# A change to a kernel

A Trainium2 kernel in raw Bass. Each change is traced through the code before it is run; then its result is given, and at the end why.

## The inputs

From the reference program:

~~~python
D_MODEL = 1024
BATCH = 1
SEQ = 512
DEPTH = 2
DEC_BATCH = 8
DEC_SEQ = 16
PAST_LEN = 512
CHUNK = 64
N_EVEN = (DEPTH + 1) // 2
N_ODD = DEPTH // 2
HEAD_DIM = 64
MIX_WIDTH = D_MODEL
FOX_WIDTH = MIX_WIDTH // 2
FOX_HEADS = FOX_WIDTH // HEAD_DIM
RW_WIDTH = MIX_WIDTH - FOX_WIDTH
RW_HEADS = RW_WIDTH // HEAD_DIM
W_LORA = 64
A_LORA = 64
G_LORA = 128
FOX_COLS = 3 * FOX_WIDTH + FOX_HEADS
RW_OFF_W = 3 * RW_WIDTH
RW_OFF_A = RW_OFF_W + W_LORA
RW_OFF_G = RW_OFF_A + A_LORA
RW_COLS = RW_OFF_G + G_LORA
EVEN_IN = FOX_COLS + RW_COLS
Q_BLOCK = 128
GM_CHUNK = 128
GM_GROUPS = 8
GM_WIDTH = D_MODEL
GM_GDIM = GM_WIDTH // GM_GROUPS
D_FF = 2816
FFN_RES_SCALE = 0.5
RMS_EPS = 1e-6
LN_EPS = 1e-5
GN_EPS = 64e-5
kernel_name = 'fox_rwkv7_gmlp_streaming_step'
~~~

The reference program's inputs, by name, type and shape:

~~~text
x_prompt: float32 [1, 512, 1024]
x_sample: float32 [8, 16, 1024]
cache_fox_k: float32 [1, 8, 512, 8, 64]
cache_fox_v: float32 [1, 8, 512, 8, 64]
cache_fox_logf: float32 [1, 8, 512, 8]
state_rwkv: float32 [1, 8, 8, 64, 64]
state_rwkv_shift: float32 [1, 8, 1, 1792]
norm_g: float32 [2, 6, 1024]
ffn_w_in: float32 [2, 2, 1024, 5632]
ffn_w_out: float32 [2, 2, 2816, 1024]
even_w_in: float32 [1, 1024, 3336]
fox_bf: float32 [1, 8]
rw_mu: float32 [1, 1792]
rw_w0: float32 [1, 512]
rw_w2: float32 [1, 64, 512]
rw_a0: float32 [1, 512]
rw_a2: float32 [1, 64, 512]
rw_g2: float32 [1, 128, 512]
rw_kk: float32 [1, 512]
rw_ka: float32 [1, 512]
rw_rk: float32 [1, 8, 64]
rw_ln_g: float32 [1, 512]
rw_ln_b: float32 [1, 512]
even_w_out: float32 [1, 1024, 1024]
gm_w_in: float32 [1, 1024, 2048]
gm_ln_g: float32 [1, 1024]
gm_ln_b: float32 [1, 1024]
gm_w_s: float32 [1, 8, 128, 128]
gm_b_s: float32 [1, 8, 128]
gm_w_out: float32 [1, 1024, 1024]
~~~

## The kernel

This version passes the check below. Parts that the changes do not touch are left out, as marked.

~~~python
import math
from contextlib import ExitStack
import concourse.bass as bass
from concourse import mybir
F32 = mybir.dt.float32
F32R = mybir.dt.float32r
ALU = mybir.AluOpType
ACT = mybir.ActivationFunctionType
AX = mybir.AxisListType.X
P = 128
D = 1024
KD = D // P
SEQ = 512
NSEQ, NEW = 8, 16
TT = SEQ // P + NSEQ * NEW // P
TOK = TT * P
# ... lines 17 to 20 left out
OUT_N = D // 512
FOXH, HEAD = 8, 64
# ... lines 23 to 27 left out
EVEN_BANKS = (4, 5, 6, 7, 0)
ODD_BANKS = (1, 2, 3, 4, 5)
# ... lines 30 to 43 left out
RW_DVE = {
    "first": """
        thrk pad kkr+ sig_g+ e+ scan+ ka+ kmod+ floor+ rbar+ khat+ p_end+ kk+ abar+ kka+ bhat+ bonus+ gb0+ gb1+ q_first+ q_unit+
    """.split(),
    "prompt": """
        gk0 gk1 lo-- kkr+ sig_g+ tn2 qn2 e+ scan+ yc- tn3 qn3 ka+ kmod+ tn4 qn4 rbar+ khat+ floor+
        tn5 qn5 p_end+ qn6 yn- kk+ abar+ kka+ bhat+ u0 bonus+ gb0+ sadd0 s0 gb1+ u1 q_first+ q_unit+
# ... lines 51 to 58 stand in the diff
    "first": """
        tanh_w+ tanh_g+ kk_sq+ sig_w+ sig_a+ ts0 ts1 p+ p_inv+ gate+ ts2 ts3 log+ inverse+
    """.split(),
    "prompt": """
        tanh_w+ tanh_g+ t_first hi-- b_tok k_tok v_tok a_tok y1a2 y1b2 sig_w+ G y1a3 y1b3 sig_a+
        kk_sq+ gate+ y1a4 y1b4 y_sq- p+ p_inv+ y1a5 y1b5 log+ y_log- y1a6 y1b6 y_inverse- inverse+ W
        u0 y_affine- u1 yt0 yt1
# ... lines 66 to 72 stand in the diff
    "first": """
        lora_wa+ lora_g+ ts0 ts1 norm+ ts2 ts3 bonus+ gram_b+
    """.split(),
    "prompt": """
        q_turn gram_k turn_b turn_k turn_v turn_a y1a2 y1b2 lora_wa+ tn2 qn2 G lora_g+ y1a3 y1b3
        mean- tn3 qn3 y1a4 y1b4 tn4 qn4 y1a5 y1b5 norm+ var- tn5 qn5 y1a6 y1b6 KV0 KV1 qn6 U W bonus+
        WS0 YB0 gram_b+ BU0 YA0 WS1 YB1 BU1 YA1
# ... lines 80 to 86 stand in the diff
    "first": """
        rk+ lt2+
    """.split(),
# ... lines 90 to 107 left out
def before(stage, what):
    total = 0
    for name, counts in STAGES.items():
        if name == stage:
            return total
        total += counts[what]
    raise KeyError(stage)
def build(nc, io):
    ctx = ExitStack()
    with ctx:
        def sb(name, shape, dt=F32):
            return ctx.enter_context(nc.sbuf_tensor(name, shape, dt))
        def sem(name):
            return ctx.enter_context(nc.semaphore(name))
        x = sb("x", [P, TT, D])
        y = sb("y", [P, TT, D])
        act_hi = sb("act_hi", [P, KD, TOK], F32R)
        act_lo = sb("act_lo", [P, KD, TOK], F32R)
# ... lines 126 to 128 left out
        with ExitStack() as states:
            state_raw, streams_state = (states.enter_context(nc.sbuf_tensor(n, [P, 4, NSEQ, HEAD], F32))
# ... lines 131 to 157 left out
        with ExitStack() as even:
            def eb(name, shape, dt=F32):
                return even.enter_context(nc.sbuf_tensor(name, shape, dt))
# ... lines 161 to 164 left out
            with ExitStack() as fox:
                def fb(name, shape, dt=F32):
                    return fox.enter_context(nc.sbuf_tensor(name, shape, dt))
# ... lines 168 to 184 left out
            with ExitStack() as wkv:
                def wb(name, shape, dt=F32):
                    return wkv.enter_context(nc.sbuf_tensor(name, shape, dt))
                rw_const = wb("rw_const", [P, RWC_N - 2 * 512])
                lora_wa, lora_g = wb("lora_wa", [P, 512]), wb("lora_g", [P, 512])
                tanh_w, sig_g = wb("tanh_w", [P, P]), wb("sig_g", [P, P])
# ... lines 191 to 200 stand in the diff
                return odd.enter_context(nc.sbuf_tensor(name, shape, F32))
            u_cols = ob("u_cols", [P, KD, TOK])
            ws, ws_t = ob("ws", [P, KD, P]), ob("ws_t", [P, KD, P])
            ws_new, ws_new_t = ob("ws_new", [P, KD, P]), ob("ws_new_t", [P, KD, P])
# ... lines 205 to 228 left out
        two_heads, eye, stream_rows = (rwc[n] for n in ("two_heads", "eye", "stream_rows"))
# ... lines 230 to 242 left out
        b_tok, k_tok, v_tok, a_tok = (xn_buf[:, 512 * i:512 * i + 512] for i in range(4))
        raw0, raw1 = (pair_raw[i][:, :, :].rearrange("p k c -> p (k c)") for i in range(2))
        G, u_tok, bT, kT = raw0[:, 0:512], raw0[:, 512:1024], raw1[:, 0:512], raw1[:, 512:1024]
        u_state, y_state = t0, t1
        rwflat = rw[:, :, :].rearrange("p i c -> p (i c)")
        state_out = rwflat[:, 0:2048].rearrange("p (j s k) -> p j s k", j=4, s=NSEQ)
        spread_u, spread_v = (rwflat[:, 4096 + 2048 * i:6144 + 2048 * i].rearrange("p (h s v) -> p h s v", h=8, s=4)
                              for i in range(2))
        ps = ctx.enter_context(nc.psum_tensor("ps", [P, 8, 512], F32))
# ... lines 252 to 260 left out
        s_row_raw = [sem("row_raw0"), sem("row_raw1")]
        s_row_hi = sem("row_hi_written")
        s_row_lo = sem("row_lo_written")
        s_row_mm = sem("row_products")
        s_out = sem("outputs_summed")
        s_evict = sem("outputs_read")
# ... lines 267 to 278 left out
        s_store, s_rsp = sem("y_stored"), sem("prompt_state_stored")
# ... lines 280 to 289 left out
        s_rwd, s_rwa, s_rwe, s_rwp = (sem(f"rw_{n}_steps") for n in ("dve", "act", "pe", "pool"))
# ... lines 291 to 295 left out
        s_early, s_ub, s_ug, s_gu = (sem(n) for n in ("early_rows_loaded", "u_times_bias", "u_times_gain", "gain_part"))
# ... lines 297 to 314 left out
        def sp_pair(sp, n, src_of):
            for c in range(2):
                sp.wait_ge(s_pair_lo[c], n + 1)
                sp.dma_start(pair_raw[c][:, :, :], src_of(c)).then_inc(s_pair_raw[c], 16)
# ... lines 319 to 328 stand in the diff
            act.activation(pair_hi[c][:, :, :], pair_raw[c][:, :, :], ACT.Copy).then_inc(s_pair_hi[c], 1)
        def dve_split_pair(dve, c, n):
# ... lines 331 to 333 left out
        def ring(base):
            return 2 if base == before("even_in", 1) else RING
        def act_split_row(act, i, base, half_base):
            n = ring(base)
            raw = early(i, base)
# ... lines 339 to 348 stand in the diff
        def dve_split_row(dve, i, base):
            n = ring(base)
            dve.wait_ge(s_row_hi, base + i + 1)
            raw = early(i, base)
            if raw is None:
                raw = row_raw[i % 2][:, :]
            dve.tensor_tensor(row_lo[i % n][:, :], raw, row_hi[i % n][:, :].bitcast(F32),
                              ALU.subtract).then_inc(s_row_lo, 1)
# ... lines 357 to 386 left out
        def split_ahead(eng, split, n):
            for c in range(2):
                split(eng, c, n)
        def row_products(pe, kt, base, left_hi, left_lo, g, k, t):
            i, bank = g * kt + k, (ODD_BANKS if g % 2 else EVEN_BANKS)[t]
            n = ring(base)
            for w, a in ((row_hi, left_hi), (row_hi, left_lo), (row_lo, left_hi)):
                mm = pe.matmul(ps[:, bank, :], a[:, k, t * P:(t + 1) * P], w[i % n][:, :],
                               start=(k == 0 and w is row_hi and a is left_hi),
                               stop=(k == kt - 1 and w is row_lo))
            if t == TT - 1:
                mm.then_inc(s_row_mm, 1)
            elif k == kt - 1:
                mm.then_inc(s_out, 1)
# ... lines 401 to 409 stand in the diff
                    for t in range(TT):
                        if k == 0 and g % 2 == 0 and t == 0:
                            pe.wait_ge(s_evict, (group_base + g) * TT + 1)
                        if k == 0 and g == 0 and t == TT - 1 and pairs_read is not None:
                            for h in range(2):
                                pe.wait_ge(s_pair_read[h], pairs_read)
                        if k == 0 and g % 2 == 1 and t == 3:
                            pe.wait_ge(s_evict, (group_base + g - 1) * TT + 3)
                        products(g, k, t)
                if by_row < kt:
                    for t in range(TT):
                        for k in range(by_row, kt):
                            if t == 0:
                                pe.wait_ge(s_row_lo, base + g * kt + k + 3)
                            if t >= 2 and k == by_row + 4 and m < NORMS:
                                if t == 2:
                                    pe.wait_ge(s_evict, (group_base + g) * TT + 1)
                                pe_turn(pe, m, t - 2)
                            products(g, k, t)
        def wait_output(eng, g, t, kt, base, group_base):
            if t < TT - 1:
                eng.wait_ge(s_out, (group_base + g) * (TT - 1) + t + 1)
            else:
                eng.wait_ge(s_row_mm, base + (g + 1) * kt)
        def splits_and_outputs(kt, groups, split, evict, last=True, first=0):
# ... lines 435 to 445 left out
        LOAD_AHEAD, SPLIT_AHEAD = 8, 4
        def first_pair_of(stage, c=0):
            n = before(stage, 0) + c * FF_K
            if stage == "even_in":
                src = lambda half: ew_in[:, :, half * P:(half + 1) * P]
            elif stage == "gm_in":
                src = lambda half: gm_in.rearrange("(k p) n -> p k n", p=P)[:, :, half * P:(half + 1) * P]
            else:
                f = int(stage[-1])
                w_in = io["ffn_w_in"][f // 2, f % 2].rearrange("(k p) n -> p k n", p=P)
                src = lambda half: w_in[:, :, c * FF_K * P + half * D_FF:c * FF_K * P + half * D_FF + P]
            return lambda sp: sp_pair(sp, n, src)
# ... lines 458 to 469 left out
        def pe_ffn(pe, f, m, m_next):
            for c in range(FF_CHUNKS):
                n0, r0, _, g0 = ffn_counts(f"ffn{f}", c)
# ... lines 473 to 483 left out
        def act_ffn(act, f, m):
            for c in range(FF_CHUNKS):
                n0, r0, h0, g0 = ffn_counts(f"ffn{f}", c)
# ... lines 487 to 508 left out
        def dve_ffn(dve, f):
            for c in range(FF_CHUNKS):
                n0, r0, h0, g0 = ffn_counts(f"ffn{f}", c)
# ... lines 512 to 534 left out
                def evict(g, t):
                    wait_output(dve, g, t, FF_K, r0, g0)
                    bank = (ODD_BANKS if g % 2 else EVEN_BANKS)[t]
                    dst = y[:, t, g * 512:(g + 1) * 512]
                    if c == 0:
                        dve.tensor_copy(dst, ps[:, bank, :]).then_inc(s_evict, 1)
                    else:
                        dve.wait_ge(s_evict, g0 * TT + 1)
                        dve.tensor_tensor(dst, dst, ps[:, bank, :], ALU.add).then_inc(s_evict, 1)
# ... lines 544 to 546 left out
        def act_norm_halves(act, m, groups):
            act.activation(warm[:, :], eps[:, 0:1], ACT.Sqrt)
            first = 10 * (m - 1)
            for t in range(TT):
                act.wait_ge(s_evict, (groups - 2) * TT + t + 2)
                if first + t:
                    act.wait_ge(s_sq[0], first + t)
                act.activation(squares[0][:, 0:512], y[:, t, 0:512], ACT.Square,
                               accum_out=stat[:, 0, t:t + 1]).then_inc(s_sq[0], 1)
# ... lines 556 to 583 left out
        def act_norm(act, m, scale, groups):
            first = 10 * (m - 1)
# ... lines 586 to 672 left out
        def sp_norm_gains(sp, m):
            layer, i = divmod(m, 3)
            if m:
                pl, pi = divmod(m - 1, 3)
                if m > 1:
                    sp.wait_ge(s_yg[0], 5 * (m - 1))
                    sp.wait_ge(s_yg[1], 5 * (m - 1))
                sp.dma_start(g_post[:, :], io["norm_g"][pl, 2 * pi + 1:2 * pi + 2, :].broadcast_to([P, D]))\
                  .then_inc(s_gpost, 16)
            if m < NORMS:
                if m:
                    sp.wait_ge(s_xn, 5 * m)
                sp.dma_start(g_pre[:, :], io["norm_g"][layer, 2 * i:2 * i + 1, :].broadcast_to([P, D]))\
                  .then_inc(s_gpre, 16)
# ... lines 687 to 1061 left out
        def pe_streams(pe):
# ... lines 1063 to 1087 left out
            def scores(b):
# ... lines 1089 to 1097 left out
                pe.matmul(ps[:, 5, 0:P], sel_all[:, b, :], c_all[:, SEQ:TOK], start=False, stop=False,
                          skip_group_check=True)
                pe.matmul(ps[:, 5, 0:P], ident[:, :], new_mask[:, b, :], start=False, stop=True,
                          skip_group_check=True).then_inc(s_sc2, 1)
# ... lines 1102 to 1226 left out
        def pool_streams(pool):
# ... lines 1228 to 1231 left out
            for h in range(2):
                rows = slice(64 * h, 64 * h + 64)
# ... lines 1234 to 1247 left out
        def head(j, h):
            return slice(P * j + HEAD * h, P * j + HEAD * h + HEAD)
        def part(n):
            return slice(HEAD * n, HEAD * n + HEAD)
# ... lines 1252 to 1257 left out
        def centred(X):
            return (t6, t7) if X == LAST else (yc, ysq)
# ... lines 1260 to 1263 left out
        V, A, E, L = (step_counts(steps) for steps in (RW_DVE, RW_ACT, RW_PE, RW_POOL))
# ... lines 1265 to 1267 left out
            def step(ins, name):
                assert next(names) == name, name
                ins.then_inc(signal, 1)
            return step
        DECAY = 0.5 * math.exp(-0.5)
        LAST = TT - 1
        def sp_rwkv_loads(sp):
# ... lines 1275 to 1280 left out
            sp.dma_start(lora_g[:, :], io["rw_g2"][0]).then_inc(s_rwc, 16)
            for j in range(4):
                for h in range(2):
# ... lines 1284 to 1293 stand in the diff
                else:
# ... lines 1295 to 1300 stand in the diff
            step(act.activation(sig_g[:, :], mixed(X, 13, 14)[:, 0, :], ACT.Tanh, scale=0.5), "tanh_g+")
        def act_kk_square(act, X, step):
            act.wait_ge(s_rwd, V["kkr", X])
            step(act.activation(t7, t6, ACT.Square), "kk_sq+")
        def act_sigmoid(act, X, step, i):
            act.wait_ge(s_rwe, E["lora_wa", X])
# ... lines 1307 to 1316 left out
        def act_gate(act, X, step):
            act.wait_ge(s_rwe, E["lora_g", X])
# ... lines 1319 to 1557 left out
        def pe_var(pe, X, step, bank):
            pe.wait_ge(s_rwa, A["y_sq", X])
            step(pe.matmul(ps[:, bank, :], two_heads, centred(X)[1], start=True, stop=True), "var-")
# ... lines 1561 to 1574 left out
        def pe_chunk(pe, X, step, c):
# ... lines 1576 to 1604 left out
            for src, keys in ((v_tok, gK), (u_tok, gB[X % 2])):
                for j, h, hh in each_head():
                    mm = pe.matmul(ps[part(h), 6 + c, part(j)],
                                   src[part(c), head(j, h)] if src is v_tok else src[part(c), part(hh)],
                                   keys[part(c), hh, 64:128], start=False, stop=(j == 3 and src is u_tok),
                                   skip_group_check=True)
# ... lines 1611 to 1617 left out
        def pe_rwkv_tile(pe, X):
# ... lines 1619 to 1636 left out
            if X:
                pe.wait_ge(s_rwa, A["gate", X + 1])
# ... lines 1639 to 1649 left out
        def pe_rwkv_streams(pe):
# ... lines 1651 to 1653 left out
            pe.wait_ge(s_rwd, V["s1", X - 1])
            pe.wait_ge(s_rwa, A["k_tok", X])
# ... lines 1656 to 1670 left out
            pe.wait_ge(s_rwa, A["ts3", -1])
            pe.wait_ge(s_rwa, A["prompt_state", X])
            pe.wait_ge(s_rwa, A["W", X])
            for q in range(NSEQ):
                for j, h, hh in each_head():
                    at = 4 * 512 + 256 * j + 2 * NEW * q
# ... lines 1677 to 1683 stand in the diff
                for c in range(2):
                    mm = pe.matmul(ps[part(c), h, part(j)], F4(u_state)[part(h), j, part(c)], ident[part(h), part(h)],
                                   start=False, stop=(j == 3), skip_group_check=True)
# ... lines 1687 to 1693 stand in the diff
                        mm = pe.matmul(ps[part(h), 6 + c, part(j)],
                                       src[part(c), head(j, h)] if src is v_tok else src[part(c), part(hh)],
# ... lines 1696 to 1733 stand in the diff
            if X > 1:
                act_y_hi(act, X - 2, step, "hi--")
            for bank, name, dst in ((4, "b", b_tok), (5, "k", k_tok), (6, "v", v_tok), (7, "a", a_tok)):
                act.wait_ge(s_rwe, E[f"turn_{name}", X])
                step(act.activation(dst, ps[:, bank, :], ACT.Copy), f"{name}_tok")
        def act_y1(act, X, step, lv):
            for i, name in enumerate("ab"):
                act.wait_ge(s_rwe, E[f"y1{name}{lv}", X])
                step(act.activation(y1[:, 256 * i:256 * i + 256], ps[:, i, 0:256], ACT.Copy), f"y1{name}{lv}")
        def act_G(act, X, step):
            act.wait_ge(s_rwe, E["G", X])
            step(act.activation(G, ps[:, 7, :], ACT.Copy), "G")
        def act_W(act, X, step):
            act.wait_ge(s_rwe, E["W", X])
            step(act.activation(ar[X % 2][:, :, 0, :].rearrange("p j (c t) -> p c j t", c=2),
                                ps[:, 2:4, 0:256].rearrange("p c (j t) -> p c j t", j=4), ACT.Copy), "W")
        def act_u(act, X, step, c):
            act.wait_ge(s_rwe, E[f"WS{c}", X])
            step(act.activation(u_tok[part(c), 0:256], ps[part(c), 0, 0:256], ACT.Copy), f"u{c}")
        def act_yt(act, X, step, c):
            act.wait_ge(s_rwe, E[f"YA{c}", X])
            if X:
                act.wait_ge(s_rwd, V["yc", X - 1])
            step(act.activation(F4(y_t)[:, :, part(c)], ps[:, 6 + c, 0:256].rearrange("p (j t) -> p j t", j=4), ACT.Copy),
                 f"yt{c}")
        def act_y_square(act, X, step, name):
            act.wait_ge(s_rwd, V["yc", X])
            step(act.activation(centred(X)[1], centred(X)[0], ACT.Square), name)
        def act_y_log(act, X, step, bank, tail):
            act.wait_ge(s_rwe, E["var", X])
            step(act.activation(centred(X)[1], ps[:, bank, :], ACT.Ln, bias=eps[:, 2:3], scale=1 / HEAD), "y_log" + tail)
        def act_y_root(act, X, step, tail):
            act.wait_ge(s_rwa, A["y_log", X])
            step(act.activation(centred(X)[1], centred(X)[1], ACT.Exp, scale=-0.5), "y_inverse" + tail)
        def act_y_affine(act, X, step, name):
            act.wait_ge(s_rwd, V["yn", X])
# ... lines 1770 to 1773 left out
        def act_y_hi(act, X, step, name):
            act.wait_ge(s_rwd, V["y_gate", X])
# ... lines 1776 to 1806 left out
        def act_rwkv_streams(act):
# ... lines 1808 to 1810 left out
            act.wait_ge(s_rwe, E["prompt_state", X])
            step(act.activation(prompt_state[:, :], ps[:, 5, 0:256], ACT.Copy), "prompt_state")
            act_y1(act, X, step, 2)
            act_y1(act, X, step, 3)
# ... lines 1815 to 1838 stand in the diff
            dve.wait_ge(s_rwe, E["gram_b", X])
            step(dve.tensor_tensor(gB[X % 2][:, 4 * h:4 * h + 4, :], F4(ps[:, 2 + h, :]),
                                   same(rwc["tril_s" if X == LAST else "tril_p"], 4), ALU.mult), f"gb{h}+")
# ... lines 1842 to 1846 left out
        def dve_gram_k(dve, X, step):
            dve.wait_ge(s_rwe, E["gram_k", X])
# ... lines 1849 to 1851 left out
        def dve_tn(dve, X, step, lv):
            dve.wait_ge(s_rwe, E[f"tn{lv}", X])
# ... lines 1854 to 1858 left out
        def dve_qn(dve, X, step, lv):
            dve.wait_ge(s_rwe, E[f"qn{lv}", X])
            dve.wait_ge(s_rwd, V["q_unit" if lv == 2 else f"qn{lv - 1}", X])
            step(dve.tensor_tensor(q_inv, q_inv, ps[:, 3, :], ALU.add), f"qn{lv}")
        def dve_yc(dve, X, step, bank, name):
            dve.wait_ge(s_rwe, E["mean", X])
            if 0 < X < LAST:
                dve.wait_ge(s_rwa, A["hi", X - 1])
                dve.wait_ge(s_rwd, V["lo", X - 1])
            step(dve.scalar_tensor_tensor(out=centred(X)[0], in0=ps[:, bank, :], scalar=-1 / HEAD, in1=y_t,
                                          op0=ALU.mult, op1=ALU.add), name)
        def dve_yn(dve, X, step, name):
            dve.wait_ge(s_rwa, A["y_inverse", X])
            dve.wait_ge(s_rwd, V["yc", X])
            step(dve.tensor_tensor(centred(X)[0], centred(X)[0], centred(X)[1], ALU.mult), name)
        def dve_y_bonus(dve, X, step, name):
            dve.wait_ge(s_rwa, A["y_affine", X])
            dve.wait_ge(s_rwd, V["bonus", X])
            step(dve.tensor_tensor(centred(X)[0], centred(X)[0], bonus[X % 3][:, :], ALU.add), name)
        def dve_y_gate(dve, X, step, name):
            dve.wait_ge(s_rwd, V["y_bonus", X])
            step(dve.tensor_tensor(centred(X)[0], centred(X)[0], gate[X % 3][:, :], ALU.mult), name)
        def dve_lo(dve, X, step, name):
            dve.wait_ge(s_rwd, V["y_gate", X])
            dve.wait_ge(s_rwa, A["hi", X])
            step(dve.tensor_tensor(act_lo[:, 4:8, columns_of(X)], F4(centred(X)[0]), act_hi[:, 4:8, columns_of(X)].bitcast(F32),
                                   ALU.subtract), name)
# ... lines 1886 to 1937 left out
        def dve_rwkv_streams(dve):
# ... lines 1939 to 1941 left out
            dve_lo(dve, X - 2, step, "lo--")
            for lv in (2, 3):
                dve_tn(dve, X, step, lv)
# ... lines 1945 to 1989 stand in the diff
            return stream_rows.rearrange("p (o s u) -> p o s u", o=1, u=1).broadcast_to([P, n, 4, HEAD])
        def pool_lt(pool, X, step, lv):
            pool.wait_ge(s_rwd, V["q_unit" if lv == 2 else "gb1", X])
            if lv > 3:
                pool.wait_ge(s_rwe, E[f"y1b{lv - 2}", X])
            if lv == 2 and X:
                pool.wait_ge(s_rwe, E["y1b6", X - 1])
# ... lines 1997 to 2019 left out
        def sp_mixer_out(sp, stage, w, load_next, first=0, last=OUT_N * KD, ahead=LOAD_AHEAD):
            r0 = before(stage, 1)
            for i in range(first, last):
                n, k = i // KD, i % KD
                if i == OUT_N * KD - ahead:
                    load_next(sp)
                sp_row(sp, i, r0, r0 // 2, w[k * P:(k + 1) * P, n * 512:(n + 1) * 512])
        def pe_mixer_out(pe, stage, m, first=0):
            pe_rows(pe, KD, OUT_N, before(stage, 1), before(stage, 2), act_hi, act_lo, lambda k: None, m, first)
        def act_mixer_out(act, stage, m, first=0):
            r0 = before(stage, 1)
            for i in range(first, OUT_N * KD):
                act_split_row(act, i, r0, r0 // 2)
                if i == KD + 3:
                    act_norm_halves(act, m, before(stage, 2) + OUT_N)
                if i == OUT_N * KD - SPLIT_AHEAD:
                    split_ahead(act, act_split_pair, before(stage, 0))
        def dve_mixer_out(dve, stage, first=0):
            r0, g0 = before(stage, 1), before(stage, 2)
            def evict(g, t):
                wait_output(dve, g, t, KD, r0, g0)
                bank = (ODD_BANKS if g % 2 else EVEN_BANKS)[t]
                dve.tensor_copy(y[:, t, g * 512:(g + 1) * 512], ps[:, bank, :]).then_inc(s_evict, 1)
            def split(i):
                dve_split_row(dve, i, r0)
                if i == OUT_N * KD - SPLIT_AHEAD:
                    split_ahead(dve, dve_split_pair, before(stage, 0))
            splits_and_outputs(KD, OUT_N, split, evict, last=False, first=first)
            return lambda t: evict(OUT_N - 1, t)
        N_GPAIR = STAGES["gm_in"][0]
        GROUPS = D // P
        HEAD_ROWS, AHEAD = 5, 7
# ... lines 2052 to 2060 stand in the diff
            sp.wait_ge(s_evict, g0 * TT + 1)
            with sp.Fori(1, N_GPAIR) as j:
                sp_pair(sp, n0 + j, lambda c: w[:, :, bass.ds(j * 256 + c * P, P)])
            sp.dma_start(ws[:, :, :], io["gm_w_s"][0].rearrange("g t s -> t g s")).then_inc(s_gm, 16)
# ... lines 2065 to 2071 left out
            sp.dma_start(ln_g[:, :], io["gm_ln_g"].broadcast_to([P, D])).then_inc(s_gm, 16)
            sp.dma_start(ln_b[:, :], io["gm_ln_b"].broadcast_to([P, D])).then_inc(s_gm, 16)
            for i in range(OUT_N * KD):
# ... lines 2075 to 2082 stand in the diff
            sp.dma_start(io["gv_s"][0].rearrange("s t d -> (s t) d"), v_new).then_inc(s_new_v, 16)
            sp.wait_ge(s_glo, TT)
            first_pair_of("ffn3")(sp)
# ... lines 2086 to 2088 left out
        def pe_gmlp(pe):
            n0, r0, g0 = (before("gm_in", i) for i in range(3))
# ... lines 2091 to 2107 left out
            def prepare(k):
                if k == 0:
                    pe.wait_ge(s_gm, 16 * spatial_loads)
                    turn_spatial(ws, 1, range(GROUPS)).then_inc(s_wt, 1)
                elif k == 1:
                    turn_spatial(ws_new, 3, range(4)).then_inc(s_wt, 1)
# ... lines 2114 to 2173 left out
        def act_gmlp(act):
            n0, r0, g0 = (before("gm_in", i) for i in range(3))
# ... lines 2176 to 2189 left out
            def evict(g, t):
                wait_output(act, g, t, KD, r0, g0)
                act.activation(y[:, t, g * 512:(g + 1) * 512], ps[:, (ODD_BANKS if g % 2 else EVEN_BANKS)[t], :],
                               ACT.Gelu, accum_out=ln_stat[:, g, t:t + 1]).then_inc(s_evict, 1)
# ... lines 2194 to 2209 left out
            def hi(t):
# ... lines 2211 to 2244 left out
        def dve_gmlp(dve):
            n0, r0, g0 = (before("gm_in", i) for i in range(3))
# ... lines 2247 to 2250 left out
            def rows(*which):
                for i in which:
                    dve_split_row(dve, i, r0)
# ... lines 2254 to 2290 left out
            def mean(t):
# ... lines 2292 to 2314 left out
            def lo(t):
# ... lines 2316 to 2348 left out
            dve.tensor_tensor(v_new, v_new, ln_b[:, :], ALU.add).then_inc(s_v_new, 1)
# ... lines 2350 to 2354 left out
        def _(sp):
# ... lines 2356 to 2359 left out
            first_pair_of("ffn0")(sp)
            sp_norm_gains(sp, 1)
            sp_ffn(sp, 0, first_pair_of("even_in"))
# ... lines 2363 to 2372 stand in the diff
            sp_ffn(sp, 1, first_pair_of("ffn2"))
            sp_norm_gains(sp, 4)
            sp_ffn(sp, 2, first_pair_of("gm_in"))
            sp_norm_gains(sp, 5)
# ... lines 2377 to 2388 left out
        def _(pool):
# ... lines 2390 to 2396 left out
            pool.affine_select(out=ident[:, :], in_=ident[:, :], compare_op=ALU.not_equal, fill=1.0,
                               base=0, pattern=[[-1, P]], channel_multiplier=1).then_inc(s_const, 1)
# ... lines 2399 to 2408 left out
            pool.memset(ws_new[:, :, :], 0.0).then_inc(s_ws0, 1)
# ... lines 2410 to 2412 left out
        def _(act):
            act.sem_inc(s_pair_read[0], 1)
# ... lines 2415 to 2419 left out
            act_streams(act)
            act_rwkv_first(act)
# ... lines 2422 to 2430 stand in the diff
            act_ffn(act, 2, 4)
            act_norm(act, 4, 0.5, before("gm_in", 2))
            act_gmlp(act)
            act_mixer_out(act, "gm_out", 5, AHEAD)
# ... lines 2435 to 2439 left out
        def _(dve):
            dve.sem_inc(s_pair_lo[0], 1)
            dve.sem_inc(s_pair_lo[1], 1)
            dve.sem_inc(s_pair_read[1], 1)
            dve.sem_inc(s_hid_lo, 1)
            dve.sem_inc(s_row_lo, 2)
            dve.sem_inc(s_evict, 1)
            dve_first_norm(dve)
            dve_norm(dve, 1, 0.5, dve_ffn(dve, 0))
            dve_even_in(dve)
            dve_prompt(dve)
            dve_streams(dve)
# ... lines 2452 to 2459 stand in the diff
            dve_norm(dve, 5, 1, dve_mixer_out(dve, "gm_out", AHEAD))
            dve.wait_ge(s_new_v, 16)
            dve_norm(dve, 6, 0.5, dve_ffn(dve, 3))
        @block.tensor
        def _(pe):
            pe.sem_inc(s_pair_mm[0], 1)
            pe.sem_inc(s_pair_mm[1], 1)
# ... lines 2467 to 2474 left out
            for X in range(4):
                pe_rwkv_tile(pe, X)
# ... lines 2477 to 2483 stand in the diff
            pe_mixer_out(pe, "gm_out", 5, HEAD_ROWS)
            pe_ffn(pe, 3, 5, 6)
OUTS = {"y_prompt": (1, SEQ, D), "y_sample": (NSEQ, NEW, D), "fk_p": (1, 1, SEQ, FOXH, HEAD),
# ... lines 2487 to 2527 left out
    arrays, io = {}, {}
    for name, a in given.items():
        arrays[f"in_{name}_dram"] = a
        io[name] = nc.dram_tensor(f"in_{name}_dram", a.shape, _mybir.dt.from_np(a.dtype), kind="ExternalInput").ap()
    for i, (name, shape) in enumerate(OUTS.items()):
        io[name] = nc.dram_tensor(f"out_{i}_dram", shape, _mybir.dt.float32, kind="ExternalOutput").ap()
# ... lines 2534 to 2536 left out
~~~

## The check

Each version is built for the chip and then run in the instruction-level simulator with its race detector on. The run must end, and the outputs must be finite and agree with the reference within bounds. A version can fail by a data race, a semaphore race, a deadlock, NaN or inf, wrong values, a read of memory that it has not written, or a refusal by the build. The simulator fills memory that was never written with NaN and refuses most reads of bytes that still belong to an earlier tile.

## Change 1, to the kernel above

~~~diff
--- before.py
+++ after.py
@@ -51,8 +51,8 @@
         sadd1 s1 y_bonus- y_gate-
     """.split(),
     "streams": """
-        gk0 gk1 lo-- tn2 qn2 tn3 qn3 yc- qn4 y0 u spread yn- yt y_bonus- yc y_gate- sadd0 s0 lo- yn
-        sadd1 s1 y_bonus sadd2 s2 y_gate sadd3 s3 lo so1 so3
+        gk0 gk1 lo-- tn2 qn2 tn3 qn3 yc- qn4 y0 u yt spread yc yn- y_bonus- y_gate- yn sadd0 s0 lo- y_bonus
+        sadd1 s1 y_gate lo sadd2 s2 sadd3 s3 so1 so3
     """.split(),
 }
 RW_ACT = {
@@ -66,7 +66,7 @@
     """.split(),
     "streams": """
         t_first hi-- b_tok k_tok v_tok a_tok prompt_state y1a2 y1b2 y1a3 y1b3 G y1a4 y1b4 y_sq- W uST
-        y_log- y_inverse- u y_affine- y_sq hi- y_log y_inverse y_affine hi so0 so2
+        u y_log- y_inverse- y_sq y_affine- y_log y_inverse hi- y_affine hi so0 so2
     """.split(),
 }
 RW_PE = {
@@ -80,7 +80,7 @@
     """.split(),
     "streams": """
         q_turn gram_k turn_b turn_k turn_v turn_a prompt_state y1a2 y1b2 tn2 qn2 G y1a3 y1b3 tn3 qn3
-        mean- y1a4 y1b4 qn4 U W ra var- UT Y mean su0 su1 var su2 su3 so0 so1 so2 so3
+        mean- y1a4 y1b4 qn4 U W ra var- UT Y mean var su0 su1 su2 su3 so0 so1 so2 so3
     """.split(),
 }
 RW_POOL = {
@@ -191,10 +191,12 @@
                 thrk = wb("two_heads_rk", [P, 4, P])
                 ar = [wb(f"ar{i}", [P, 4, 2, P]) for i in range(2)]
                 state = [wb(f"state{i}", [P, 256]) for i in range(2)]
-                gB_odd = wb("gB_odd", [P, 8, P])
-                gate = [wb(f"gate{i}", [P, 512]) for i in range(3)]
-                bonus = [wb(f"bonus{i}", [P, 512]) for i in range(3)]
                 p_end = [wb(f"p_end{i}", [P, 4 * NSEQ]) for i in range(2)]
+                gate = [wb("gate0", [P, 512])]
+                wb("to_rows_2_and_3", [P, 428])
+                gB_odd, gate2, bonus2 = wb("gB_odd", [P, 8, P]), wb("gate2", [P, 512]), wb("bonus2", [P, 512])
+                gate += [wb("gate1", [P, 512]), gate2]
+                bonus = [wb("bonus0", [P, 512]), wb("bonus1", [P, 512]), bonus2]
                 y_t, yc, ysq = (wb(n, [P, 512])[:, :] for n in ("y_t", "yc", "ysq"))
         with ExitStack() as odd:
             def ob(name, shape):
@@ -319,10 +321,17 @@
         def sp_row(sp, i, base, half_base, src):
             if early(i, base) is not None:
                 return
-            sp.wait_ge(s_row_lo, base + (i - 3 if 6 <= i < 8 and base in early_rows else i + 1))
+            last = i - 2 if early(i - 2, base) is None else i - 6
+            sp.wait_ge(s_row_lo, base + last + 3)
             sp.dma_start(row_raw[i % 2][:, :], src).then_inc(s_row_raw[i % 2], 16)
+        early_rows = {}
         def early(i, base):
-            return early_rows[base][i - 2] if base in early_rows and 2 <= i < 6 else None
+            return early_rows[base].get(i) if base in early_rows else None
+        def sp_early_rows(sp, base, rows, src_of):
+            if rows[0] > 2:
+                sp.wait_ge(s_row_lo, base + rows[0] - 7 + 3 + 3)
+            for i in rows:
+                sp.dma_start(early(i, base), src_of(i)).then_inc(s_early, 16)
         def act_split_pair(act, c, n):
             act.wait_ge(s_pair_raw[c], (n + 1) * 16)
             act.wait_ge(s_pair_mm[c], n + 1)
@@ -339,10 +348,10 @@
             if raw is None:
                 raw = row_raw[i % 2][:, :]
                 act.wait_ge(s_row_raw[i % 2], (half_base + i // 2 + 1) * 16)
-                if i < 2 and base in early_rows:
-                    act.sem_inc(s_row_raw[i], 32)
-            elif i == 2:
-                act.wait_ge(s_early, 16 * 4)
+                if i in (0, 1, 7, 8) and base in early_rows:
+                    act.sem_inc(s_row_raw[i % 2], 32)
+            elif i in (2, 9):
+                act.wait_ge(s_early, 16 * (8 * list(early_rows).index(base) + (4 if i == 2 else 8)))
             if base + i >= n:
                 act.wait_ge(s_row_mm, base + max(0, i - n + 1))
             act.activation(row_hi[i % n][:, :], raw, ACT.Copy).then_inc(s_row_hi, 1)
@@ -401,9 +410,9 @@
         def pe_rows(pe, kt, groups, base, group_base, left_hi, left_lo, left_ready, m=None, first=0, pairs_read=None):
             def products(g, k, t):
                 row_products(pe, kt, base, left_hi, left_lo, g, k, t)
-            for g in range(groups):
+            for g in range(first // kt, groups):
                 by_row = kt - TAIL if m is not None and g == groups - 1 else kt
-                for k in range(first if g == 0 else 0, by_row):
+                for k in range(first % kt if g == first // kt else 0, by_row):
                     pe.wait_ge(s_row_lo, base + g * kt + k + 3)
                     if g == 0:
                         left_ready(k)
@@ -1284,10 +1293,25 @@
                     sp.dma_start(state_raw[part(h), j, :, :], io["state_rwkv"][0, :, 2 * j + h].rearrange("s v k -> v s k"))\
                       .then_inc(s_st, 16)
         def sp_rwkv(sp):
+            r0 = before("even_out", 1)
+            def even_out_row(i):
+                return row_of(io["even_w_out"][0], i)
+            def rows(*which):
+                for i in which:
+                    sp_row(sp, i, r0, r0 // 2, even_out_row(i))
+            rows(0, 1)
+            sp.wait_ge(s_rwe, E["ts3", -1])
+            sp_early_rows(sp, r0, range(2, 6), even_out_row)
             sp.wait_ge(s_rwa, A["prompt_state", LAST])
             for h in range(2):
                 sp.dma_start(io["rs_p"][0, 0].rearrange("(p h) v k -> h v p k", h=2)[h],
                              prompt_state[part(h), :].rearrange("p (j k) -> p j k", j=4)).then_inc(s_rsp, 16)
+            rows(6, 7)
+            sp_early_rows(sp, r0, range(9, 13), even_out_row)
+            rows(8, 13)
+            sp.wait_ge(s_rwe, E["su0", LAST])
+            first_pair_of("ffn1")(sp)
+            rows(14)
             for j in range(4):
                 if j % 2:
                     sp.wait_ge(s_rwd, V[f"so{j}", LAST])
@@ -1295,6 +1319,9 @@
                     sp.wait_ge(s_rwa, A[f"so{j}", LAST])
                 for h in range(2):
                     store(sp, io["rs_s"][0, :, 2 * j + h].rearrange("s v k -> v s k"), state_out[part(h), j, :, :])
+                if j == 1:
+                    rows(15)
+            sp_norm_gains(sp, 2)
         p_kk, p_ka, p_rk, p_lng, p_lnb = (par[:, a:a + 4] for a in range(14, 34, 4))
         def act_tanhs(act, X, step):
             step(act.activation(tanh_w[0:64, :], mixed(X, 12, 13)[0:64, 0, :], ACT.Tanh), "tanh_w+")
@@ -1677,7 +1704,7 @@
                     mm = pe.matmul(flat[part(h), at:at + 2 * NEW], streams_state[part(h), j, q, :],
                                    ar[X % 2][part(h), j, :, NEW * q:NEW * q + NEW], start=True, stop=True)
             step(mm, "ra")
-            pe_var(pe, X - 1, step, 7)
+            pe_var(pe, X - 1, step, 2)
             pe.wait_ge(s_rwa, A["uST", X])
             pe.wait_ge(s_rwe, E["U", X])
             for j, h, hh in each_head():
@@ -1687,7 +1714,6 @@
             step(mm, "UT")
             pe.wait_ge(s_rwa, A["u", X])
             pe.wait_ge(s_rwd, V["u", X])
-            pe.wait_ge(s_rwa, A["y_log", X - 1])
             for src, keys in ((v_tok, gK), (u_tok, gB[X % 2])):
                 for j, h, hh in each_head():
                     for c in range(2):
@@ -1696,38 +1722,60 @@
                                        keys[part(c), hh, 64:128], start=(j == 0 and src is v_tok),
                                        stop=(j == 3 and src is u_tok), skip_group_check=True)
             step(mm, "Y")
+            r0 = before("even_out", 1)
+            def rows(k, tiles=range(TT)):
+                pe.wait_ge(s_row_lo, r0 + k + 3)
+                for t in tiles:
+                    row_products(pe, KD, r0, act_hi, act_lo, 0, k, t)
+            pe.wait_ge(s_rwd, V["y0", X])
+            pe.wait_ge(s_evict, before("even_out", 2) * TT + 1)
+            rows(0, (0, 1))
             pe.wait_ge(s_rwd, V["yt", X])
-            step(pe.matmul(ps[:, 2, :], two_heads, y_t, start=True, stop=True), "mean")
+            step(pe.matmul(ps[:, 3, :], two_heads, y_t, start=True, stop=True), "mean")
+            rows(0, (2, 3, 4))
+            pe.wait_ge(s_rwa, A["y_sq", X])
+            step(pe.matmul(ps[:, 1, :], two_heads, centred(X)[1], start=True, stop=True), "var")
             def state_update(j):
-                bank = (4, 0, 6, 4)[j]
-                if j == 0:
-                    pe.wait_ge(s_rwd, V["y0", X])
-                if j == 3:
-                    pe.wait_ge(s_rwd, V["sadd0", X])
                 pe.wait_ge(s_rwp, L["spread_u", X])
                 pe.wait_ge(s_rwd, V["spread", X])
                 for w, values in ((k_tok, spread_v), (b_tok, spread_u)):
                     for h in range(2):
                         for c in range(2):
-                            mm = pe.matmul(ps[part(h), bank + c, 0:256], w[part(c), head(j, h)],
+                            mm = pe.matmul(ps[part(h), 2 + c, SU_AT[j]], w[part(c), head(j, h)],
                                            values[part(c), 4 * h + j, :, :].rearrange("p s v -> p (s v)"),
-                                           start=(w is k_tok), stop=(w is b_tok))
+                                           start=(w is k_tok), stop=(w is b_tok), skip_group_check=True)
                 step(mm, f"su{j}")
-            state_update(0)
-            state_update(1)
-            pe.wait_ge(s_rwa, A["y_sq", X])
-            step(pe.matmul(ps[:, 3, :], two_heads, centred(X)[1], start=True, stop=True), "var")
-            state_update(2)
-            state_update(3)
-            for j in range(4):
-                bank = (2, 3, 0, 1)[j]
+            def state_turn(j):
                 pe.wait_ge(s_rwd, V[f"s{j}", X])
-                pe.wait_ge(s_rwa, A["y_log", X])
                 for s in range(NSEQ):
                     for h in range(2):
-                        mm = pe.matmul(ps[part(h), bank, part(s)], streams_state[part(h), j, s, :],
+                        mm = pe.matmul(ps[part(h), SO_BANK[j], part(s)], streams_state[part(h), j, s, :],
                                        ident[part(h), part(h)], start=True, stop=True)
                 step(mm, f"so{j}")
+            rows(1)
+            pe.wait_ge(s_rwa, A["y_log", X - 1])
+            pe.wait_ge(s_rwd, V["yc", X])
+            state_update(0)
+            rows(2)
+            state_update(1)
+            rows(3)
+            pe.wait_ge(s_rwd, V["lo", X])
+            rows(4)
+            pe.wait_ge(s_rwd, V["sadd0", X])
+            state_update(2)
+            rows(5)
+            pe.wait_ge(s_rwd, V["sadd1", X])
+            state_update(3)
+            pe.wait_ge(s_rwa, A["y_log", X])
+            state_turn(0)
+            rows(6)
+            pe.wait_ge(s_rwd, V["sadd3", X])
+            state_turn(1)
+            pe.wait_ge(s_rwa, A["so0", X])
+            state_turn(2)
+            rows(7)
+            state_turn(3)
+        SU_AT, SO_BANK = [slice(256 * (j % 2), 256 * (j % 2) + 256) for j in range(4)], (1, 2, 1, 3)
         def act_tokens(act, X, step):
             act.wait_ge(s_rwe, E["q_turn", X])
             step(act.activation(t_inv, ps[:, 2, :], ACT.Copy), "t_first")
@@ -1815,24 +1863,41 @@
             act_G(act, X, step)
             act_y1(act, X, step, 4)
             act_y_square(act, X - 1, step, "y_sq-")
+            r0 = before("even_out", 1)
+            def rows(*which):
+                for i in which:
+                    act_split_row(act, i, r0, r0 // 2)
+            act.wait_ge(s_rwe, E["y1b3", X])
+            act.wait_ge(s_rwd, V["y_gate", X - 2])
+            rows(0, 1, 2, 3)
             act_W(act, X, step)
             act.wait_ge(s_rwe, E["ra", X])
             step(act.activation(u_state.rearrange("p (j q t) -> p j q t", j=4, q=NSEQ), from_states(0), ACT.Copy), "uST")
-            act_y_log(act, X - 1, step, 7, "-")
-            act_y_root(act, X - 1, step, "-")
             act.wait_ge(s_rwe, E["UT", X])
             step(act.activation(u_tok[:, 0:256], ps[:, 0, 0:256], ACT.Copy), "u")
+            act_y_log(act, X - 1, step, 2, "-")
+            act_y_root(act, X - 1, step, "-")
+            act_y_square(act, X, step, "y_sq")
             act_y_affine(act, X - 1, step, "y_affine-")
-            act_y_square(act, X, step, "y_sq")
+            act_y_log(act, X, step, 1, "")
+            act_y_root(act, X, step, "")
             act_y_hi(act, X - 1, step, "hi-")
-            act_y_log(act, X, step, 3, "")
-            act_y_root(act, X, step, "")
             act_y_affine(act, X, step, "y_affine")
             act_y_hi(act, X, step, "hi")
-            for j in (0, 2):
+            def state(j):
                 act.wait_ge(s_rwe, E[f"so{j}", X])
-                step(act.activation(state_out[:, j, :, :], ps[:, (2, 0)[j // 2], :]
+                step(act.activation(state_out[:, j, :, :], ps[:, SO_BANK[j], :]
                                     .rearrange("p (s k) -> p s k", s=NSEQ), ACT.Copy), f"so{j}")
+            act.wait_ge(s_rwd, V["lo", X])
+            rows(*range(4, 12))
+            state(0)
+            rows(12, 13)
+            state(2)
+            rows(14)
+            act.wait_ge(s_rsp, 32)
+            act_norm_halves(act, 2, before("even_out", 2) + OUT_N)
+            rows(15)
+            split_ahead(act, act_split_pair, before("even_out", 0))
         def from_states(a):
             return flat[:, 4 * 512:6 * 512].rearrange("p (j q a t) -> p j q a t", j=4, q=NSEQ, a=2)[:, :, :, a, :]
         def dve_gram_b(dve, X, step, h):
@@ -1945,45 +2010,63 @@
                 dve_qn(dve, X, step, lv)
             dve_yc(dve, X - 1, step, 7, "yc-")
             dve_qn(dve, X, step, 4)
+            r0, g0 = before("even_out", 1), before("even_out", 2)
+            def rows(*which):
+                for i in which:
+                    dve_split_row(dve, i, r0)
+            rows(0, 1, 2, 3)
             dve.wait_ge(s_rwa, A["uST", X])
             step(dve.tensor_copy(y_state.rearrange("p (j q t) -> p j q t", j=4, q=NSEQ), from_states(1)), "y0")
             dve.wait_ge(s_rwe, E["UT", X])
             step(dve.tensor_copy(u_tok[:, 256:512], ps[:, 1, 0:256]), "u")
-            dve.wait_ge(s_rwd, V["u", X])
-            step(dve.tensor_tensor(spread_u[:, 4:8, :, :], over_streams(u_tok[:, 256:512], 4), streams_mask(4), ALU.mult),
-                 "spread")
-            dve_yn(dve, X - 1, step, "yn-")
             dve.wait_ge(s_rwe, E["Y", X])
             step(dve.tensor_tensor(F4(y_t).rearrange("p j (c t) -> p c j t", c=2),
                                    F4(y_state).rearrange("p j (c t) -> p c j t", c=2),
                                    ps[:, 6:8, 0:256].rearrange("p c (j t) -> p c j t", j=4), ALU.add), "yt")
-            dve_y_bonus(dve, X - 1, step, "y_bonus-")
+            dve.wait_ge(s_rwd, V["u", X])
+            step(dve.tensor_tensor(spread_u[:, 4:8, :, :], over_streams(u_tok[:, 256:512], 4), streams_mask(4), ALU.mult),
+                 "spread")
             def state_add(j):
-                bank = (4, 0, 6, 4)[j]
                 S = streams_state[:, j, :, :]
                 dve.wait_ge(s_rwe, E[f"su{j}", X])
                 step(dve.tensor_tensor(S.rearrange("p (c q) v -> p c q v", c=2), S.rearrange("p (c q) v -> p c q v", c=2),
-                                       ps[:, bank:bank + 2, 0:256].rearrange("p c (q v) -> p c q v", q=4), ALU.add),
-                     f"sadd{j}")
+                                       ps[:, 2:4, SU_AT[j]].rearrange("p c (q v) -> p c q v", q=4), ALU.add), f"sadd{j}")
                 dve.wait_ge(s_rwd, V[f"sadd{j}", X])
                 step(dve.tensor_tensor(S, S, p_end[X % 2][:, NSEQ * j:NSEQ * j + NSEQ]
                                        .rearrange("p (s o) -> p s o", o=1).broadcast_to([P, NSEQ, HEAD]), ALU.mult),
                      f"s{j}")
-            dve_yc(dve, X, step, 2, "yc")
+            def state_out_of(j):
+                dve.wait_ge(s_rwe, E[f"so{j}", X])
+                step(dve.tensor_copy(state_out[:, j, :, :], ps[:, SO_BANK[j], :].rearrange("p (s k) -> p s k", s=NSEQ)),
+                     f"so{j}")
+            def evict(g, t):
+                wait_output(dve, g, t, KD, r0, g0)
+                bank = (ODD_BANKS if g % 2 else EVEN_BANKS)[t]
+                dve.tensor_copy(y[:, t, g * 512:(g + 1) * 512], ps[:, bank, :]).then_inc(s_evict, 1)
+            dve_yc(dve, X, step, 3, "yc")
+            dve_yn(dve, X - 1, step, "yn-")
+            dve_y_bonus(dve, X - 1, step, "y_bonus-")
             dve_y_gate(dve, X - 1, step, "y_gate-")
+            dve_yn(dve, X, step, "yn")
             state_add(0)
             dve_lo(dve, X - 1, step, "lo-")
-            dve_yn(dve, X, step, "yn")
+            dve_y_bonus(dve, X, step, "y_bonus")
             state_add(1)
-            dve_y_bonus(dve, X, step, "y_bonus")
+            dve_y_gate(dve, X, step, "y_gate")
+            dve_lo(dve, X, step, "lo")
+            rows(*range(4, 10))
             state_add(2)
-            dve_y_gate(dve, X, step, "y_gate")
+            rows(10, 11)
             state_add(3)
-            dve_lo(dve, X, step, "lo")
-            for j in (1, 3):
-                dve.wait_ge(s_rwe, E[f"so{j}", X])
-                step(dve.tensor_copy(state_out[:, j, :, :], ps[:, (3, 1)[j // 2], :]
-                                     .rearrange("p (s k) -> p s k", s=NSEQ)), f"so{j}")
+            rows(12)
+            state_out_of(1)
+            rows(13)
+            for t in range(TT):
+                evict(0, t)
+            state_out_of(3)
+            rows(14, 15)
+            split_ahead(dve, dve_split_pair, before("even_out", 0))
+            return lambda t: evict(1, t)
         def over_streams(a, n):
             return a.rearrange("p (h o v) -> p h o v", h=n, o=1).broadcast_to([P, n, 4, HEAD])
         def streams_mask(n):
@@ -2052,9 +2135,15 @@
         FIRST, SECOND = range(0, 3), range(3, TT)
         spatial_loads = 4 + 2 * NSEQ
         gm_in = io["gm_w_in"][0]
-        early_rows = {before("gm_out", 1): [a[:, :, :].rearrange("p k c -> p (k c)")[:, 512 * h:512 * h + 512]
-                                            for a in (ws, ws_new) for h in range(2)]}
+        even_early = [state_raw[:, j, :, :].rearrange("p s v -> p (s v)") for j in range(4)]
+        early_rows[before("even_out", 1)] = {i + n: a for i, a in enumerate(even_early) for n in (2, 9)}
+        gm_early = [a[:, :, :].rearrange("p k c -> p (k c)")[:, 512 * h:512 * h + 512] for a in (ws, ws_new) for h in range(2)]
+        early_rows[before("gm_out", 1)] = {i + n: a for i, a in enumerate(gm_early) for n in (2, 9)}
         v_new = u_cols[:, :, :].rearrange("p k c -> p (k c)")[:, 0:D]
+        def row_of(w, i):
+            return w[i % KD * P:(i % KD + 1) * P, i // KD * 512:(i // KD + 1) * 512]
+        def gm_out_row(i):
+            return row_of(io["gm_w_out"][0], i)
         def sp_gmlp(sp):
             n0, r0, g0 = (before("gm_in", i) for i in range(3))
             w = gm_in.rearrange("(k p) n -> p k n", p=P)
@@ -2075,8 +2164,7 @@
                 n, k = i // KD, i % KD
                 if i == 13:
                     sp.wait_ge(s_wt, 3)
-                    for e, raw in enumerate(early_rows[before("gm_out", 1)], 2):
-                        sp.dma_start(raw, io["gm_w_out"][0][e * P:(e + 1) * P, 0:512]).then_inc(s_early, 16)
+                    sp_early_rows(sp, before("gm_out", 1), range(2, 6), gm_out_row)
                 sp_row(sp, i, r0, r0 // 2, gm_in[k * P:(k + 1) * P, D + n * 512:D + (n + 1) * 512])
         def sp_new_v_and_first_pair(sp):
             sp.wait_ge(s_v_new, 1)
@@ -2363,10 +2451,7 @@
             sp_even_in(sp)
             sp_even_outputs(sp)
             sp_streams(sp)
-            sp_mixer_out(sp, "even_out", io["even_w_out"][0], None, 0, 2)
             sp_rwkv(sp)
-            sp_norm_gains(sp, 2)
-            sp_mixer_out(sp, "even_out", io["even_w_out"][0], first_pair_of("ffn1"), 2)
             sp.wait_ge(s_rsp, 32)
             sp.wait_ge(s_store, sum(stores))
             sp_norm_gains(sp, 3)
@@ -2422,9 +2507,6 @@
             for X in range(4):
                 act_rwkv_tile(act, X)
             act_rwkv_streams(act)
-            act.wait_ge(s_rsp, 32)
-            act.wait_ge(s_rwd, V["so3", 4])
-            act_mixer_out(act, "even_out", 2)
             act_norm(act, 2, 1, before("ffn1", 2))
             act_ffn(act, 1, 3)
             act_norm(act, 3, 0.5, before("ffn2", 2))
@@ -2452,8 +2534,7 @@
             dve_rwkv_first(dve)
             for X in range(4):
                 dve_rwkv_tile(dve, X)
-            dve_rwkv_streams(dve)
-            dve_norm(dve, 2, 1, dve_mixer_out(dve, "even_out"))
+            dve_norm(dve, 2, 1, dve_rwkv_streams(dve))
             dve_norm(dve, 3, 0.5, dve_ffn(dve, 1))
             dve_norm(dve, 4, 0.5, dve_ffn(dve, 2))
             dve_gmlp(dve)
@@ -2477,7 +2558,7 @@
             pe_rwkv_streams(pe)
             pe.wait_ge(s_rwa, A["so2", 4])
             pe.wait_ge(s_rwd, V["so3", 4])
-            pe_mixer_out(pe, "even_out", 2)
+            pe_mixer_out(pe, "even_out", 2, KD)
             pe_ffn(pe, 1, 2, 3)
             pe_ffn(pe, 2, 3, 4)
             pe_gmlp(pe)
~~~

### Trace

1. The hunks, in order.
- RW_DVE, RW_ACT and RW_PE "streams" lists are reordered.
- The wkv allocations are reordered: gate0, a 428-word pad, then gB_odd, gate2, bonus2, gate1, bonus0, bonus1.
- `sp_row` waits on the last user of its raw slot. `early` becomes a dict lookup, and `sp_early_rows` is new.
- `act_split_row` corrects `s_row_raw` at rows 0, 1, 7, 8 and waits on `s_early` at rows 2 and 9.
- `pe_rows` can start at a later group.
- `sp_rwkv` loads all even_out rows, the ffn1 pair and the gains.
- PE streams: var- moves to bank 2, mean to 3, var to 1. State updates use halves of banks 2 and 3, and group 0 products are interleaved.
- ACT and DVE streams gain the row splits, and DVE gains the group 0 evictions.
- `early_rows` gains even_out (`state_raw`). Both stages get keys 2..5 and 9..12.
- `sp_gmlp` loads `range(2, 6)` through the helper.
- Calls in the engine blocks are trimmed.

2. Step lists against code. PE: `ra`, var-, UT, Y, mean, var, su0, su1, su2, su3, so0..so3 matches its list. ACT: W, uST, u, y_log-, y_inverse-, y_sq, y_affine-, y_log, y_inverse, hi-, y_affine, hi, so0, so2 matches. DVE: y0, u, yt, spread, yc, yn-, y_bonus-, y_gate-, yn, sadd0, s0, lo-, y_bonus, sadd1, s1, y_gate, lo, sadd2, s2, sadd3, s3, so1, so3 matches. `assert next(names) == name` holds for these.

3. Raw slots in even_out. Rows outside the dict are 0, 1, 6, 7, 8, 13, 14, 15. Slot 0 carries 0, 6, 8, 14, and ACT expects 1, 4, 5, 8 sixteens above the base. Row 0 gives 1, `sem_inc(..., 32)` makes 3, row 6 makes 4, row 8 makes 5, the correction makes 7, and row 14 makes 8. Slot 1 carries 1, 7, 13, 15, and ACT expects 1, 4, 7, 8. The values are 1, 3, 4, 6, 7, 8. Both agree.

4. Can a correction race with the next DMA on that semaphore? Row 6 has `early(4)` set, so `last = i - 6` is 0, and SP waits for row 0's low part. That follows ACT's row 0 activation, which follows the `sem_inc`. Row 13 falls back to row 7 and row 14 to row 8 in the same way. `sp.wait_ge(s_row_lo, base + last + 3)` closes it.

5. Even early rows. `even_early` has four slots. Rows 2..5 load after `E["ts3", -1]`, once the transposes have read `state_raw`. For rows 9..12 the helper waits `base + 9 - 7 + 6`, which is base + 8, so row 5 has been split. ACT row 2 waits 16*(0+4) = 64 and row 9 waits 128. SP gives 64 and then 64 more. The counts agree.

6. Aliased rings. ACT starts rows 0..3 only after `E["y1b3", X]` and `V["y_gate", X - 2]`. Tile 3's gB_odd reads on PE precede y1b3 of tile 4. gate[2] and bonus[2] belong to tile 2, whose y_gate is the named wait. The ring's placement is in left-out lines.

7. PSUM banks. Row 0's first tiles use banks 4 and 5 after `V["y0", X]`; tiles 2 to 4 use 6, 7 and 0 after `V["yt", X]`. var in bank 1 follows `V["u", X]`. State updates in banks 2 and 3 follow `A["y_log", X - 1]` and `V["yc", X]`. Within those banks, su1 writes columns 256:512 with no wait on sadd0, which reads columns 0:256 of the same banks. su3 waits for sadd1 but not sadd2. The bytes are disjoint, yet the Trainium skill's PSUM page says a TensorE write and a VectorE read in one bank and quadrant collide at any columns. Rows(2) lies between su0 and su1, which spaces that pair. su3 and sadd2 have only rows(5) between them. This is an exposed hazard of the bank rule. Whether the detector counts disjoint columns is not shown, so it stays a possible B.

8. Accumulation bits. su1's `start=True` clears the bits of banks 2 and 3 after su0's `stop`. Su0's data stays, because only bits are cleared, so sadd0's values survive.

9. Now gm_out, whose dictionary also changed. `gm_early` has four slots and the comprehension `for n in (2, 9)` gives keys 2..5 and 9..12. Who loads rows 9..12? The hunk in `sp_gmlp` reads `sp_early_rows(sp, before("gm_out", 1), range(2, 6), gm_out_row)`. No other hunk calls the helper for gm_out. Unprinted lines are unchanged from a version where `sp_early_rows` did not exist and rows 9..12 went through `row_raw`.

10. Does `sp_mixer_out` load them? It calls `sp_row` for each i, and `sp_row` begins `if early(i, base) is not None: return`. For 9, 10, 11 and 12 it returns with no DMA.

11. What does ACT expect? Insertion order gives even_out index 0 and gm_out index 1. At row 2 ACT waits 16*(8+4) = 192; supply is 128 from even_out plus 64, which is met. `act_mixer_out(act, "gm_out", 5, AHEAD)` runs i from 7 to 15, so row 9 is split there. It waits 16*(8+8) = 256. Supply remains 192. Earlier code needed exactly `16 * 4` on this semaphore for the gm rows, so no unseen increment is implied.

12. Consequence. ACT stops at row 9. `s_row_hi` for row 9 never comes, DVE stops in `dve_split_row`, and PE stops on `s_evict`. SP can issue 13 and 14 (last users 7 and 8), but row 15 waits for row 13's low part. No engine can add to `s_early`, so the stop is permanent.

13. Remaining places. `pe_mixer_out(pe, "even_out", 2, KD)` starts at g = 1, k = 0, and its t = 3 wait covers banks 4 and 5 through `s_evict`. `row_of` is defined before the engine blocks run. The deferred `evict(1, t)` goes to `dve_norm`.

14. Weighing. The missing load of gm_out rows 9..12 is certain on every schedule: 192 against 256. The shared halves of banks 2 and 3 come earlier in time, but only count if disjoint columns are flagged. The forecast is a deadlock at ACT's `s_early` wait in gm_out.

Verdict before the run: it deadlocks (chance of passing: 3 in 100).

### Result

The version failed with a data race.

~~~text
PsumBankConflict: PSUM bank conflict (core 0): DVE READ(ps) and the earlier PE WRITE(ps) both use PSUM bank 2, partitions 0-31, and nothing orders them: the earlier instruction is PE instruction #7079 and engine DVE is only synchronized with PE instructions through #7063.
Prior Instruction I-11939 :  PE Matmult wait:S[rw_dve_steps]>=192 out=[dt.float32@ps_set+1280:[[4096, 64], [1, 256]]] in=[dt.float32@rw_set+6400:[[8960, 64], [1, 256]], dt.float32@xn_buf_set+640:[[2048, 64], [1, 64]]] start_tensor_calc=True stop_tensor_calc=False tile_size=(64, 64) tile_position=(0, 0) 
Current Instruction I-5006 : DVE TensorTensor wait:S[rw_pe_steps]>=216 out=[dt.float32@streams_state_set:[[2048, 128], [1, 512]]] in=[dt.float32@streams_state_set:[[2048, 128], [1, 512]], dt.float32@ps_set+1024:[[4096, 128], [512, 2], [1, 256]]] op=AluOpType.add  update:S[rw_dve_steps]++1
~~~

## Trying a fix

Step 7 found it: DVE I-5006, `sadd0`, reads bank 2 while PE I-11939, `su1`, writes columns 256 on; `su3` against `sadd2` is alike. Reading after the odd update supplies the order without stalling PE. Steps 9 to 12's missing gm_out load is mended too.

~~~diff
--- before.py
+++ after.py
@@ -2029,5 +2029,5 @@
             def state_add(j):
                 S = streams_state[:, j, :, :]
-                dve.wait_ge(s_rwe, E[f"su{j}", X])
+                dve.wait_ge(s_rwe, E[f"su{j | 1}", X])
                 step(dve.tensor_tensor(S.rearrange("p (c q) v -> p c q v", c=2), S.rearrange("p (c q) v -> p c q v", c=2),
                                        ps[:, 2:4, SU_AT[j]].rearrange("p c (q v) -> p c q v", q=4), ALU.add), f"sadd{j}")
@@ -2107,4 +2107,6 @@
                 if i == OUT_N * KD - ahead:
                     load_next(sp)
+                if i == 9:
+                    sp_early_rows(sp, r0, range(9, 13), lambda e: row_of(w, e))
                 sp_row(sp, i, r0, r0 // 2, w[k * P:(k + 1) * P, n * 512:(n + 1) * 512])
         def pe_mixer_out(pe, stage, m, first=0):
~~~

Each pair of updates now ends before its adds; `V["lo", X]` already holds `su2` behind `sadd1`. `su1` needs only rows split earlier, and `su3` needs row 5, split before `sadd2`, so no wait cycle appears. The gm_out loads bring `s_early` from 192 to 256. The remaining risk is an unseen ring size, which must be at least 6 for row 13, and a left-out call that may not reach row 9 in `sp_mixer_out`. Chance of passing: 72 in 100.

The patched version passed the check.

The pass confirms that nothing else failed the check; it was not run on a chip. The patch cures the conflict but gives up the overlap of `sadd0` with `rows(2)` and of `sadd2` with `rows(5)`; the overlaps with `su1` and `su3` were the fault itself. "without stalling PE" is too strong: PE gains no wait, yet its `V["lo", X]` wait stands behind the later `sadd0`. The gm_out hunk was not tested alone; its unseen call was guessed at.

## Why change 1 failed

Two engines need an order per bank and quadrant, whatever the columns. The rule stands in the Trainium skill's PSUM page, and the message reports a breach of it. `SU_AT` separates columns only. Before the change `su0` and `su1` had banks 4/5 and 0/1, `su2` had 6/7, and `su3`, back in 4/5, waited for `sadd0`.

On a chip, an overlap in time raises `PSUM_COLLISION` and corrupts data. The 15 matmuls make that less likely but do not exclude it (not run).

The trace in hindsight. Step 7 had the banks, the columns and both pairs, then went wrong with "Rows(2) lies between su0 and su1, which spaces that pair" and "stays a possible B". Spacing in PE's queue orders nothing against DVE, and the only wait inside `rows(2)` concerns a row that DVE split before `y0`. The page that the step itself cites says disjoint columns collide. Only the detector's view was open, and the message shows that the detector counts them. Step 14 then ranked the later fault first, although the streams stage comes before gm_out.

Steps 9 to 12 are sound as far as the print goes. The first run stopped before gm_out, so the hang was never seen. The patched version loads those four rows in `sp_mixer_out`, and its pass does not show by itself that the load was missing.

To carry over. When a change lets two engines access one PSUM bank and quadrant, by reads or writes, look for an order between the two accesses that semaphore waits supply, directly or through other instructions. Neither disjoint columns nor intervening matmuls supply that order.
